# A change to a kernel

A Trainium2 kernel in raw Bass. Each change is traced through the code before it is run; then its result is given, and at the end why.

## The inputs

From the reference program:

~~~python
D_MODEL = 1024
BATCH = 1
SEQ = 256
DEPTH = 2
CHUNK = 64
POOL_WIDTH = D_MODEL // 4
POOL_WINDOWS = (2, 4, 8, 16)
POOL_GROUPS = len(POOL_WINDOWS)
POOL_GROUP_DIM = POOL_WIDTH // POOL_GROUPS
CONV_WIDTH = D_MODEL // 4
CONV_KERNEL = 31
ATTN_HEADS = 8
HEAD_DIM = 64
ATTN_WIDTH = ATTN_HEADS * HEAD_DIM
N_BRANCH = 3
Q_BLOCK = 128
D_FF = 2816
N_EXPERTS = 8
TOP_K = 2
D_FF_EXPERT = 3584
EPS = 1e-6
N_DENSE = (DEPTH + 1) // 2
N_MOE = DEPTH // 2
OFF_POOL = 0
OFF_CONV = OFF_POOL + POOL_WIDTH
OFF_Q = OFF_CONV + 2 * CONV_WIDTH
OFF_K = OFF_Q + ATTN_WIDTH
OFF_V = OFF_K + ATTN_WIDTH
OFF_F = OFF_V + ATTN_WIDTH
OFF_G = OFF_F + ATTN_HEADS
IN_COLS = OFF_G + N_BRANCH * D_MODEL
kernel_name = "hybrid_pool_conv_fox_moe_trunk"
_drawn_inputs = setup_inputs
def setup_inputs(seed: int = 0) -> dict:
    key = jax.random.key(seed)
    ks = jax.random.split(key, 32)
    L, D = DEPTH, D_MODEL
    nrm = lambda k, shape, fan_in: jax.random.normal(k, shape, jnp.float32) * (fan_in ** -0.5)
    gain = lambda k, shape: 1.0 + 0.05 * jax.random.normal(k, shape, jnp.float32)
    small = lambda k, shape: 0.02 * jax.random.normal(k, shape, jnp.float32)
    return {
        "x": jax.random.normal(ks[0], (BATCH, SEQ, D), jnp.float32),
        "g_mix": gain(ks[1], (L, D)),
        "w_in": nrm(ks[2], (L, D, IN_COLS), D),
        "b_gate": small(ks[3], (L, N_BRANCH * D)),
        "b_forget": jax.random.uniform(ks[4], (L, ATTN_HEADS), jnp.float32, 1.0, 6.0),
        "pool_w": nrm(ks[5], (L, POOL_GROUPS, POOL_GROUP_DIM, POOL_GROUP_DIM), POOL_GROUP_DIM),
        "pool_scale": gain(ks[6], (L, POOL_WIDTH)),
        "conv_w": nrm(ks[7], (L, CONV_KERNEL, CONV_WIDTH), CONV_KERNEL),
        "conv_b": small(ks[8], (L, CONV_WIDTH)),
        "conv_ln_g": gain(ks[9], (L, CONV_WIDTH)),
        "conv_ln_b": small(ks[10], (L, CONV_WIDTH)),
        "q_norm_g": gain(ks[11], (L, HEAD_DIM)),
        "k_norm_g": gain(ks[12], (L, HEAD_DIM)),
        "w_br_pool": nrm(ks[13], (L, POOL_WIDTH, D), POOL_WIDTH),
        "w_br_conv": nrm(ks[14], (L, CONV_WIDTH, D), CONV_WIDTH),
        "w_br_attn": nrm(ks[15], (L, ATTN_WIDTH, D), ATTN_WIDTH),
        "w_out": nrm(ks[16], (L, D, D), D),
        "g_ffn": gain(ks[17], (L, D)),
        "ffn_w1": nrm(ks[18], (N_DENSE, D, D_FF), D),
        "ffn_w3": nrm(ks[19], (N_DENSE, D, D_FF), D),
        "ffn_w2": nrm(ks[20], (N_DENSE, D_FF, D), D_FF),
        "router_w": nrm(ks[21], (N_MOE, D, N_EXPERTS), D),
        "exp_w1": nrm(ks[22], (N_MOE, N_EXPERTS, D, D_FF_EXPERT), D),
        "exp_w3": nrm(ks[23], (N_MOE, N_EXPERTS, D, D_FF_EXPERT), D),
        "exp_w2": nrm(ks[24], (N_MOE, N_EXPERTS, D_FF_EXPERT, D), D_FF_EXPERT),
    }
def setup_inputs(seed=0):
    import zlib
    import numpy as np
    out = dict(_drawn_inputs(seed))
    spreads = {}
    factors = {'b_gate': 2.678, 'conv_ln_b': 2.748, 'k_norm_g': 3.007}
    for name, (base, spread) in spreads.items():
        noise = np.random.default_rng([zlib.crc32(name.encode()), seed]).standard_normal(out[name].shape)
        drawn = base * np.exp(spread * noise) if base else spread * noise
        out[name] = __import__('jax').numpy.asarray(drawn.astype(out[name].dtype))
    for name, factor in factors.items():
        out[name] = (out[name] * factor).astype(out[name].dtype)
    return out
~~~

## The kernel

This version passes the check below. Parts that the changes do not touch are left out, as marked.

~~~python
from contextlib import ExitStack
import numpy as np
import concourse.bass as bass
from concourse import mybir
F32 = mybir.dt.float32
F32R = mybir.dt.float32r
I32 = mybir.dt.int32
U32 = mybir.dt.uint32
ALU = mybir.AluOpType
ACT = mybir.ActivationFunctionType
AX_X = mybir.AxisListType.X
P = 128
D = 1024
KC = D // P
S = 256
TT = S // P
DEPTH = 2
HEADS = 8
# ... lines 19 to 23 left out
OFF_POOL, OFF_CONV, OFF_Q, OFF_K, OFF_V, OFF_F, OFF_G = 0, 256, 768, 1280, 1792, 2304, 2312
D_FF = 2816
D_EXP = 3584
EXPERTS = 8
EXTRA_JOBS = 3
EPS = 1e-6
# ... lines 30 to 42 stand in the diff
DENSE_PIECES = 3 * DENSE_BLOCKS
EXP_BLOCKS = D_EXP // 512
JOB_PIECES = 6 * EXP_BLOCKS
WIDE = 3
BASE = [0, MIX_PIECES + DENSE_PIECES]
DENSE0 = MIX_PIECES
MOE0 = BASE[1] + MIX_PIECES
UNITS = 37
ACT_UNITS = [0, 1, 3, 8] + list(range(9, 21))
DVE_UNITS = [2, 4, 5, 6, 7] + list(range(21, 37))
UNIT_PIECE = list(range(21)) + [21] * 4 + [22] * 4 + [23] * 2 + [24] * 2 + list(range(25, 29))
UNIT_BANK = [0, 1, 2, 4, 5, 0, 1, 2, 4] + [u % 3 for u in range(9, UNITS - 1)] + [1]
# ... lines 55 to 70 left out
def pieces_of_mixer(l, w_in, w_br_pool, w_br_conv, w_br_attn, w_out):
    win = w_in[l].rearrange("(k p) n -> p k n", p=P)
    wout = w_out[l].rearrange("(k p) n -> p k n", p=P)
# ... lines 74 to 80 stand in the diff
    assert len(out) == MIX_PIECES
    return out
def trunk(nc, xt, consts, params, w_in, w_br_pool, w_br_conv, w_br_attn, w_out,
          ffn_w1, ffn_w3, ffn_w2, exp_w1, exp_w3, exp_w2, out):
    with ExitStack() as ctx:
        def sb(name, shape, dt=F32):
            return ctx.enter_context(nc.sbuf_tensor(name, shape, dt))
        def sem(name):
# ... lines 89 to 97 stand in the diff
            def nb(name, shape, dt=F32R):
                return normed.enter_context(nc.sbuf_tensor(name, shape, dt))
            wfH = nb("wf_high", [P, SMALL])
            wfL = nb("wf_low", [P, SMALL])
            hH = nb("h_high", [P, KC, S])
            hL = nb("h_low", [P, KC, S])
        sb("fill_wf", [P, 2 * SMALL - 48])
# ... lines 105 to 113 left out
        warm, root2, rtok = misc[:, 0:1], misc[:, 2:4], misc[:, 4:6]
        f8 = rinv[0:8, S:2 * S]
        with ExitStack() as mix:
            def mb(name, shape, dt=F32):
                return mix.enter_context(nc.sbuf_tensor(name, shape, dt))
            fg = mb("fg", [P, 6, TT * HEADS])
# ... lines 120 to 129 left out
            vt = mb("vt", [P, TT, 512])
# ... lines 131 to 145 left out
        with ExitStack() as dense_:
            def db(name, shape, dt=F32):
                return dense_.enter_context(nc.sbuf_tensor(name, shape, dt))
# ... lines 149 to 180 left out
        jobf = sb("jobf", [P, 16])
        jobi = sb("jobi", [P, 16], I32)
        gcol = sb("gate_column", [P, TT])
# ... lines 184 to 190 stand in the diff
            dve_step act_step wf_high wf_low zeros par_in tables ones_set f_raw f_copied d_y
            d_scaled d_silu d_mult d_high d_low d_res
            r_logits r_lg r_exp r_pick r_rank x_turned x_copied xg_turned ht_high ht_low
# ... lines 194 to 197 left out
        raw_in = [sem(f"raw_in{i}") for i in range(RING)]
        def C(i, n=1):
            return cst[:, i:i + n, :].rearrange("p a b -> p (a b)")
        def A(l, i, n=1):
            return par[:, l, i:i + n]
        ident = C(C_IDENT)
        def fold(ap, k):
            return ap.rearrange("p (k n) -> p k n", k=k)
        def num(c, r):
            return c if isinstance(r, int) and r == 0 else r * RING + c
        def unit_ready(eng, l, u):
            if UNIT_LAST[u]:
                eng.wait_ge(s["used"], BASE[l] + UNIT_PIECE[u] + 1)
            else:
                eng.wait_ge(s["unit_part"], PARTS * l + UNIT_LAST[:u + 1].count(False))
        def x_ready(eng, nn, m):
            if nn == 0:
                eng.wait_ge(x_in[m], 16)
            elif nn == 2:
# ... lines 217 to 242 stand in the diff
            sp.dma_start(par[:, 0, 0:A_POOLW], params[:, 0, 0:A_POOLW]).then_inc(s["gains_in"], 16)
# ... lines 244 to 253 stand in the diff
            for l in range(DEPTH):
                for n, (src, k) in enumerate(pieces_of_mixer(l, w_in, w_br_pool, w_br_conv, w_br_attn, w_out)):
                    if l or n:
                        load_piece(sp, BASE[l] + n, 0, src, k)
                    if l == 0 and n == 1:
                        sp.dma_start(par[:, 0, A_POOLW:], params[:, 0, A_POOLW:]).then_inc(s["par_in"], 16)
                        sp.dma_start(par[:, 1, :], params[:, 1, :]).then_inc(s["par_in"], 16)
                    if l == 0 and n == 2:
                        sp.dma_start(cst[:], consts).then_inc(s["const_in"], 16)
                if l == 0:
                    load_piece(sp, DENSE0, 0, d1[:, :, 0:S], KC)
                    load_piece(sp, DENSE0 + 1, 0, d3[:, :, 0:S], KC)
                    def pair(i):
                        for u in range(2):
                            c = DENSE0 + 2 + 3 * u
                            at = bass.ds(i * (2 * S) + (u + 1) * S, S)
# ... lines 270 to 312 left out
        def _(pool):
# ... lines 314 to 321 left out
            for l in range(DEPTH):
# ... lines 323 to 326 left out
                for m in range(4):
                    pool.wait_ge(s["unit_used_dve"], len(DVE_UNITS) * l + DVE_UNITS.index(25 + m) + 1)
                    dst = hf[:, 2 * m:2 * m + 2, :]
                    nc.gpsimd.tensor_tensor(dst, dst, gate[:, 8 + 2 * m:8 + 2 * m + 2, :],
                                            ALU.add).then_inc(s["two_merged"], 1)
# ... lines 332 to 334 left out
            pool.wait_ge(s["unit_used_dve"], len(DVE_UNITS) + DVE_UNITS.index(33) + 1)
# ... lines 336 to 341 left out
        def _(act):
# ... lines 343 to 348 left out
            def x_scaled(nn, m):
# ... lines 350 to 356 left out
                squares(nn, m)
                if nn == 1:
                    return
                for k in (2 * m, 2 * m + 1):
                    ins = nc.scalar.activation(xgf[:, k, :], xT[:, k, :], ACT.Copy, scale=A(1, A_GFFN + k))
                ins.then_inc(s["xg_full"], 1)
# ... lines 363 to 369 stand in the diff
                                     scale=1.0 / D).then_inc(s["norm_root"], 1)
                for c in ahead:
                    split_high(act, c)
                for g in range(4):
                    act.wait_ge(s["norm_h"], 8 * nn + 2 * g + 2)
                    nc.scalar.activation(hH[:, 2 * g:2 * g + 2, :], hf[:, 2 * g:2 * g + 2, :],
# ... lines 376 to 382 stand in the diff
                    unit_ready(act, l, u)
                    for m in range(2):
                        g = 2 * (u - P_GATE) + m
                        ins = nc.scalar.activation(gate[:, g, :], bank[UNIT_BANK[u]][:, m * S:m * S + S], ACT.Tanh,
                                                   bias=half[:, g:g + 1], scale=0.5)
                    ins.then_inc(s["unit_used_act"], 1)
                def attn_out(c):
# ... lines 390 to 392 left out
                    nc.scalar.activation(attn[c % 2], bank[7][:, 0:S], ACT.Copy).then_inc(s["values_copied"], 1)
                def attn_high(c):
                    act.wait_ge(s["values_copied"], 4 * l + c + 1)
                    nc.scalar.activation(yH[:, 4 + c, :], attn[c % 2], ACT.Copy).then_inc(s["y_high_done"], 1)
# ... lines 397 to 400 left out
                for n in range(3, MIX_PIECES):
                    if n in (16, 18, 20, 22):
# ... lines 403 to 406 left out
                        nc.scalar.activation(probT[:], bank[6][:, 0:384], ACT.Copy).then_inc(s["prob_t_out"], 1)
                        nc.scalar.activation(probT_odd[:, 0:128], bank[6][:, 384:512], ACT.Copy).then_inc(s["prob_t_out"], 1)
                        nc.scalar.activation(probT_odd[:, 128:384], bank[7][:, S:2 * S], ACT.Copy).then_inc(s["prob_t_out"], 1)
# ... lines 410 to 416 left out
                    if n == 6:
# ... lines 418 to 420 left out
                        nc.scalar.activation(fg[:, 3, :], fg[:, 2, :], ACT.Ln, bias=C(C_ONES)[:, 0:1]).then_inc(s["act_step"], 1)
                    if n == 5:
                        nc.scalar.activation(identr[:], ident, ACT.Copy).then_inc(s["consts_r"], 1)
                        nc.scalar.activation(maskr[:], C(C_MASK), ACT.Copy).then_inc(s["consts_r"], 1)
                    if n == 13:
                        act.wait_ge(s["pooled_ready"], l + 1)
                        nc.scalar.activation(pooled, fold(bank[3][:], 2), ACT.Copy).then_inc(s["pool_in_ready"], 1)
                    if n == 15:
                        act.wait_ge(s["y_full"], 2 * l + 1)
                        nc.scalar.activation(yH[:, 0:2, :], yf[:], ACT.Copy).then_inc(s["y_high_done"], 1)
# ... lines 431 to 439 left out
                    if n == 23:
# ... lines 441 to 443 left out
                        nc.scalar.activation(yH[:, 2:4, :], yf[:], ACT.Copy).then_inc(s["y_high_done"], 1)
# ... lines 445 to 447 left out
                    if 7 <= n <= 10:
                        u = n - 3
                        unit_ready(act, l, u)
                        nc.scalar.activation(qsq[:, u % 2, :], bank[UNIT_BANK[u]][:], ACT.Square).then_inc(s["qk_sq"], 1)
                    split_high(act, b + n)
                    if n in (3, 4):
                        u = n - 3
                        unit_ready(act, l, u)
# ... lines 456 to 463 stand in the diff
                        unit_ready(act, l, 3)
                        nc.scalar.activation(cs[:].rearrange("p c t -> p (c t)"), bank[UNIT_BANK[3]][:], ACT.Tanh,
                                             scale=0.5).then_inc(s["unit_used_act"], 1)
                    if 8 <= n <= 11:
                        u = n - 4
                        act.wait_ge(s["qk_stats"], 4 * l + u - P_Q + 1)
                        if u > P_Q:
                            act.wait_ge(s["unit_used_dve"], len(DVE_UNITS) * l + DVE_UNITS.index(u - 1) + 1)
# ... lines 472 to 475 left out
                    if n == 11:
                        unit_ready(act, l, P_POOL)
                        nc.scalar.activation(pt_, fold(bank[UNIT_BANK[P_POOL]][:], 2), ACT.Copy).then_inc(s["unit_used_act"], 1)
                    if n == 12:
                        act.wait_ge(s["bias_sum"], l + 1)
                        nc.scalar.activation(crow[0:64, :], bank[6][0:64, 0:384], ACT.Copy).then_inc(s["bias_high"], 1)
# ... lines 482 to 533 left out
            def experts():
# ... lines 535 to 551 left out
                def gathers_out(ns, p, first=GATHER_BANKS):
                    for n in ns:
                        low, g = GATHER_PARTS[n]
                        act.wait_ge(s["m_gather"], p * 8 + (n + 1))
                        dst = (hgL if low else hgH)[:, 2 * g:2 * g + 2, :]
# ... lines 557 to 575 left out
                def job(j, p, b):
                    r0, c = j * EXP_BLOCKS, MOE0
                    first = isinstance(j, int) and j == 0
# ... lines 579 to 628 left out
                squares(0, m)
            act.wait_ge(s["first_in"], 16)
            nc.scalar.activation(wh[0][:, 0:PIECE // 2], raw[0][:, 0:PIECE // 2], ACT.Copy).then_inc(s["first_high"], 1)
# ... lines 632 to 645 stand in the diff
        def _(dve):
            steps = [0]
            def step(ins):
                ins.then_inc(s["dve_step"], 1)
                steps[0] += 1
# ... lines 651 to 658 stand in the diff
                dve.wait_ge(s["norm_step"], nn + 1)
                def low(g):
                    dve.wait_ge(s["h_high_done"], 4 * nn + g + 1)
                    nc.vector.tensor_tensor(hL[:, 2 * g:2 * g + 2, :], hf[:, 2 * g:2 * g + 2, :],
                                            hH[:, 2 * g:2 * g + 2, :].bitcast(F32),
# ... lines 664 to 670 stand in the diff
                    if k >= 3 and k % 2:
                        low(k // 2 - 1)
                low(3)
            def x_scaled_low(nn, m):
                dve.wait_ge(s["xg_high"], 4 * nn + m + 1)
                for k in (2 * m, 2 * m + 1):
                    ins = nc.vector.scalar_tensor_tensor(
                        out=yL[:, k, :], in0=xT[:, k, :], scalar=A(nn // 2, (A_GMIX, A_GFFN)[nn % 2] + k),
                        in1=yH[:, k, :].bitcast(F32), op0=ALU.mult, op1=ALU.subtract)
                ins.then_inc(s["xg_low"], 1)
            def mixer(l):
                b = BASE[l]
                norm(2 * l)
# ... lines 684 to 691 stand in the diff
                    for c, k in taps[tapped[0]:tapped[0] + n]:
                        tapped[0] += 1
                        w = A(l, A_CONVW + c * TAPS + k)
                        if k == 0:
                            step(nc.vector.tensor_scalar(cv[:, c, :], zp[:, c, 0:S], w, A(l, A_CONVB + c), ALU.mult, ALU.add))
# ... lines 697 to 702 left out
                        else:
                            ins.then_inc(s["ln_taps"], 1)
# ... lines 705 to 709 left out
                def head_norm(h):
# ... lines 711 to 713 left out
                    for t, (a, z) in enumerate(((0, 128), (128, 384))):
                        nc.vector.tensor_scalar(prob[:, h % 2, a:z], prob[:, h % 2, a:z], pinv[:, h % 2, t:t + 1],
                                                None, ALU.mult).then_inc(s["prob_done"], 1)
                def branch(u):
                    br, m = divmod(u - 21, 4)
                    unit_ready(dve, l, u)
                    dst = hf[:, 2 * m:2 * m + 2, :]
# ... lines 721 to 724 left out
                    ins.then_inc(s["unit_used_dve"], 1)
# ... lines 726 to 750 left out
                for n in range(3, MIX_PIECES):
# ... lines 752 to 775 left out
                    if n == 22:
# ... lines 777 to 783 left out
                        for c in range(CONVC):
                            nc.vector.tensor_scalar(cv[:, c, :], cv[:, c, :], A(l, A_LNB + c), None,
                                                    ALU.add).then_inc(s["ln_v"], 1)
                    if n == 23:
# ... lines 788 to 792 left out
                        nc.vector.tensor_scalar(yf[:], cs[:], 0.5, None, ALU.mult).then_inc(s["y_full"], 1)
                        dve.wait_ge(s["y_high_done"], 6 * l + HIGH_ORDER[2])
                        nc.vector.tensor_tensor(yL[:, 2:4, :], yf[:], yH[:, 2:4, :].bitcast(F32),
                                                ALU.subtract).then_inc(s["y_low_done"], 1)
# ... lines 797 to 805 left out
                    if n == 26:
# ... lines 807 to 809 left out
                        merged_low(1)
                        branch(31)
                        merged_low(2)
# ... lines 813 to 822 stand in the diff
                        nc.vector.tensor_scalar(fg[:, 4, :], fg[:, 0, :], 0.0, None, ALU.min).then_inc(s["f_soft"], 1)
                    split_low(dve, b + n)
                    if n == 6:
                        dve.wait_ge(s["unit_used_act"], len(ACT_UNITS) * l + ACT_UNITS.index(3) + 1)
                        step(nc.vector.tensor_scalar(cs[:], cs[:], 0.5, 0.5, ALU.mult, ALU.add))
                        stepped()
                        nc.vector.tensor_tensor(zp[:, :, PAD:], cs[:], fold(bank[UNIT_BANK[2]][:], 2),
                                                ALU.mult).then_inc(s["unit_used_dve"], 1)
                        dve.wait_ge(s["unit_used_dve"], len(DVE_UNITS) * l + 1)
                    if 8 <= n <= 11:
                        u = n - 4
                        dve.wait_ge(s["qk_root"], 4 * l + u - P_Q + 1)
                        step(nc.vector.reciprocal(rinv[:], rt[:]))
                        stepped()
                        nc.vector.scalar_tensor_tensor(
                            out=qk[:, 2 * (u - P_Q):2 * (u - P_Q) + 2, :], in0=fold(bank[UNIT_BANK[u]][:], 2),
                            scalar=A(l, A_QG if u < P_K else A_KG), in1=fold(rinv[:], 2),
                            op0=ALU.mult, op1=ALU.mult).then_inc(s["unit_used_dve"], 1)
                    if n == 9:
                        dve.wait_ge(s["act_step"], 2 * l + 2)
                        dve.wait_ge(s["nlf_zero"], l + 1)
                        for at in (0, 32):
                            nc.vector.tensor_tensor(nlf[:, :, at:at + 8], fg[:, 3, :].rearrange("p (t h) -> p t h", t=TT),
                                                    fg[:, 4, :].rearrange("p (t h) -> p t h", t=TT),
                                                    ALU.subtract).then_inc(s["nlf_in"], 1)
                        nc.vector.tensor_tensor(sel8[:], ident[:, 0:8], ident[:, 32:40],
                                                ALU.add).then_inc(s["head_rows"], 1)
                    if n == 12:
                        dve.wait_ge(s["bias_high"], l + 1)
                        nc.vector.tensor_tensor(crow[32:64, :], bank[6][32:64, 0:384], crow[32:64, :].bitcast(F32),
                                                ALU.subtract).then_inc(s["bias_low"], 1)
# ... lines 854 to 864 left out
            def dense():
                norm(1)
                def block_steps(par_, before, last=False, first=False):
                    if last:
                        dve.wait_ge(s["d_low"], before)
                    if first:
                        both = rinv[:, 0:S].unsqueeze(1).to_broadcast([P, 2, S])
                        dve.wait_ge(s["used"], DENSE0 + 2)
                        for m, b in enumerate((0, 2)):
                            at = slice(m * S, m * S + S)
# ... lines 875 to 902 left out
                for m in range(4):
                    if m < 3:
                        dve.wait_ge(s["d_y"], m + 1)
                    else:
                        dve.wait_ge(s["used"], BASE[1])
                    nc.vector.tensor_tensor(xT[:, 2 * m:2 * m + 2, :], xT[:, 2 * m:2 * m + 2, :], fold(bank[4 + m][:], 2),
                                            ALU.add).then_inc(s["d_res"], 1)
# ... lines 910 to 915 left out
            def ht_low(f):
# ... lines 917 to 919 left out
                nc.vector.scalar_tensor_tensor(out=htL[:, t, cols], in0=bank[XG_BANKS[f]][:], scalar=rtok[:, t:t + 1],
                                               in1=htH[:, t, cols].bitcast(F32), op0=ALU.mult,
                                               op1=ALU.subtract).then_inc(s["ht_low"], 1)
            def route():
# ... lines 924 to 930 stand in the diff
                dve.wait_ge(s["norm_step"], 4)
                dve.wait_ge(s["r_logits"], 1)
                for t in range(TT):
                    step(nc.vector.tensor_scalar(lg[:, t, :], bank[7][:, 8 * t:8 * t + 8], rtok[:, t:t + 1], None, ALU.mult))
# ... lines 935 to 940 left out
                nc.vector.tensor_tensor(wt[:, 0, :], top[:, :, 1], top[:, :, 0], ALU.subtract).then_inc(s["r_lg"], 1)
# ... lines 942 to 949 left out
                nc.vector.tensor_tensor(sel, pick[:, 0], pick[:, 1], ALU.add).then_inc(s["r_pick"], 1)
# ... lines 951 to 1013 left out
            def add_rows(count, q):
                dve.wait_ge(s["m_comb"], count + q + 1)
                dst = xacc[:, q // 2, 512 * (q % 2):512 * (q % 2) + 512]
                nc.vector.tensor_tensor(dst, dst, bank[COMBINE_BANKS[q]][:], ALU.add).then_inc(s["m_add"], 1)
            def experts():
# ... lines 1019 to 1021 left out
                def mult(count, up_done, a):
# ... lines 1023 to 1038 left out
                def job(j, p, b):
                    r0, c = j * EXP_BLOCKS, MOE0
                    first = isinstance(j, int) and j == 0
# ... lines 1042 to 1052 left out
                    for i in range(WIDE):
# ... lines 1054 to 1071 left out
                        if i == 1:
                            make_perm(perm[:, :, b * P:b * P + P], j + 2, "m_perm")
                            make_perm(permC, j, "m_permc")
                            nc.vector.tensor_copy(gcol[:].unsqueeze(2), jobs[:, 2, :, bass.ds(j, 1)]).then_inc(s["m_gate"], 1)
# ... lines 1076 to 1098 left out
            nc.vector.memset(wh[5][:, 0:512].bitcast(F32), 0.0).then_inc(s["ones_set"], 1)
            dve.wait_ge(s["gains_in"], 16)
            for m in range(4):
                if m == 2:
                    dve.wait_ge(s["first_high"], 1)
                    nc.vector.tensor_tensor(wl[0][:, 0:PIECE // 2], raw[0][:, 0:PIECE // 2], wh[0][:, 0:PIECE // 2].bitcast(F32),
                                            ALU.subtract).then_inc(s["first_low"], 1)
# ... lines 1106 to 1115 stand in the diff
                mixer(l)
                dense() if l == 0 else experts()
        @block.tensor
        def _(pe):
            def keep_awake(count, b, lhs, rhs):
                for i in range(count):
                    pe.matmul(bank[b][:], lhs, rhs, start=True, stop=True)
            def norm_stats(nn):
                pe.wait_ge(s["square_sums"], 3 * nn + 3)
# ... lines 1125 to 1138 stand in the diff
                    ins = pe.transpose(bank[b][:, at + 8 * t:at + 8 * t + 8], f8[:, t * P:t * P + P], C(C_IDENT)[0:8, 0:8])
                ins.then_inc(s[name], 1)
            def bank_free(l, u):
                v = UNIT_BEFORE[u]
# ... lines 1143 to 1149 stand in the diff
                    if m and between:
# ... lines 1151 to 1164 stand in the diff
                pe.wait_ge(s["squares"], 12 + m + 1)
                for k in (2 * m, 2 * m + 1):
                    for t in range(TT):
                        ins = pe.matmul(bank[(3, 6)[t]][:, 0:1], hf[:, k, t * P:t * P + P], ones[:, 0:1],
                                        start=k == 0, stop=k == KC - 1)
                return ins
            def turn_group(src, b, f, name):
# ... lines 1172 to 1180 left out
                pe.wait_ge(s["xg_full"], 2)
                for f in range(2):
                    turn_group(xgf, XG_BANKS[f], f, "xg_turned")
# ... lines 1184 to 1191 stand in the diff
                                pe.wait_ge(s["xg_low"], 8 * l + k // 2 + 1)
                            at = slice(t * P, t * P + P)
                            ins = products(pe, dst[t], [(yH[:, k, at], yL[:, k, at], H[:, k, :], L[:, k, :])],
                                           start=k == 0, stop=k == KC - 1)
                        return ins
                    pe.wait_ge(*((s["split_done"], b + 1) if l else (s["first_low"], 1)))
                    for ks in (range(4), range(4, 6), range(6, KC)):
# ... lines 1199 to 1204 left out
                def norm_column():
                    if l == 0:
                        pe.wait_ge(s["const_in"], 16)
                    pe.wait_ge(s["norm_step"], 2 * l + 1)
# ... lines 1209 to 1217 stand in the diff
                    pe.wait_ge(s["unit_used_act"], len(ACT_UNITS) * l + 4)
                    pe.wait_ge(s["f_soft"], 2 * l + 2)
                    for c in range(2):
# ... lines 1221 to 1237 left out
                def bias_sums():
                    pe.wait_ge(s["nlf_in"], 2 * l + 2)
# ... lines 1240 to 1242 left out
                    pe.matmul(bank[6][0:64, 256:384], nlf[:, 1, :], C(C_UPTO), start=False,
                              stop=True).then_inc(s["bias_sum"], 1)
                def pair_scores(j):
                    pe.wait_ge(s["unit_used_dve"], len(DVE_UNITS) * l + DVE_UNITS.index(P_K + j // 2) + 1)
                    if j == 0:
                        pe.wait_ge(s["bias_low"], l + 1)
                        pe.wait_ge(s["consts_r"], 2 * l + 2)
                        pe.wait_ge(s["head_rows"], l + 1)
                        pe.wait_ge(s["rows_zero"], l + 1)
# ... lines 1252 to 1289 left out
                for n in range(P_BRPOOL):
                    if n == P_V:
                        values_first()
                        continue
                    H, L = take_piece(pe, b + n)
                    if n in (P_V + 1, P_POOL):
                        bank_free(l, n)
                        a_h, a_l = (hH, hL) if n == P_POOL else (yH, yL)
# ... lines 1298 to 1318 stand in the diff
                        pool_means()
                    if n == 10:
                        pool_map()
                    if n == 16:
                        pe.wait_ge(s["y_full"], 2 * l + 1)
                        pe.wait_ge(s["ln_taps"], 2 * l + 2)
# ... lines 1325 to 1335 left out
                for n in range(P_BRPOOL, P_OUT):
                    first, K, units = {P_BRPOOL: (0, 2, 4), P_BRCONV: (2, 2, 4), P_BRATTN: (4, 4, 2), P_BRATTN + 1: (4, 4, 2)}[n]
                    need = {P_BRPOOL: LOW_ORDER[0], P_BRCONV: LOW_ORDER[2], P_BRATTN: 6, P_BRATTN + 1: 6}[n]
                    pe.wait_ge(s["y_low_done"], 6 * l + need)
                    H, L = take_piece(pe, b + n, 0, K)
# ... lines 1341 to 1343 left out
                for n in range(P_OUT, MIX_PIECES):
# ... lines 1345 to 1347 left out
                    H, L = take_piece(pe, b + n)
# ... lines 1349 to 1364 left out
            def dense():
                def up(c, r, b, H_in=hH, L_in=hL, ahead=False):
                    H, L = take_piece(pe, c, r)
                    for ks in ((range(6), range(6, KC)) if ahead else (range(KC),)):
# ... lines 1369 to 1373 left out
                        for m in range(2):
                            for k in ks:
# ... lines 1376 to 1379 left out
                                at = (1 - m if c == DENSE0 + 1 else m) * S
# ... lines 1381 to 1384 left out
                def down(c, r, count, stop=False):
                    gh, gl = (gH2, gL2) if stop else (gH, gL)
                    H, L = take_piece(pe, c, r, 2)
# ... lines 1388 to 1408 left out
            def experts():
                still = hH[:, 0, 0:P], hH[:, 0:2, :].rearrange("p a b -> p (a b)")
                still = hH[:, 0, 0:P], hH[:, 0:2, :].rearrange("p a b -> p (a b)")
# ... lines 1412 to 1415 left out
                token_sums(3).then_inc(s["norm_stats"], 1)
                logits(6)
# ... lines 1418 to 1424 stand in the diff
                sel = [jobs[:, 0, t, 0:8] for t in range(TT)]
                pe.matmul(bank[7][:, 32:40], C(C_BEFORE), sel[0], start=True, stop=True)
# ... lines 1427 to 1444 left out
                def up(c, r, banks, kn, side, gathered=None):
                    for k0 in range(0, KC, kn):
                        if gathered is not None and k0:
                            pe.wait_ge(s["m_gout"], gathered)
                        H, L = take_piece(pe, c, r, kn)
# ... lines 1450 to 1464 left out
                def down(c, r, count, us, start=False, stop=False):
                    for u in us:
                        pe.wait_ge(s["m_low"], count + u // 2)
                        H, L = take_piece(pe, c, r, 2)
# ... lines 1469 to 1570 left out
    return np.ascontiguousarray(np.stack([np.asarray(b, np.float32) for b in blocks], 1))
def channels(a):
    return np.asarray(a).reshape(-1, P).T
def layer_params(i, l):
    out = np.zeros((P, N_PARAM), np.float32)
    def put(at, a):
        out[:, at:at + a.shape[1]] = a
# ... lines 1578 to 1585 left out
    put(A_LNB, channels(i["conv_ln_b"][l]))
    put(A_QG, np.concatenate([i["q_norm_g"][l]] * 2)[:, None])
    put(A_KG, np.concatenate([i["k_norm_g"][l]] * 2)[:, None])
    put(A_BF, np.broadcast_to(np.asarray(i["b_forget"][l])[None, :], (P, HEADS)))
    out[:, A_EPS] = EPS
    out[:, A_EPS64] = EPS * HD
# ... lines 1592 to 1598 stand in the diff
def kernel(**inputs):
    import concourse.bacc as bacc
    from concourse.bass_utils import run_bass_kernel_spmd
    i = {k: np.asarray(v) for k, v in inputs.items()}
    arrays = {
        "xt": np.ascontiguousarray(i["x"][0].T.reshape(KC, P, S).transpose(1, 0, 2)),
        "consts": constants(),
        "params": np.ascontiguousarray(np.stack([layer_params(i, l) for l in range(DEPTH)], 1)),
    }
# ... lines 1608 to 1614 stand in the diff
    return run_bass_kernel_spmd(nc, [arrays], core_ids=[0]).results[0]["out"]
~~~

## The check

Each version is built for the chip and then run in the instruction-level simulator with its race detector on. The run must end, and the outputs must be finite and agree with the reference within bounds. A version can fail by a data race, a semaphore race, a deadlock, NaN or inf, wrong values, a read of memory that it has not written, or a refusal by the build. The simulator fills memory that was never written with NaN and refuses most reads of bytes that still belong to an earlier tile. The race detector takes semaphore waits and drains, with what follows from them, as order. Queue order serves between TensorE's matmuls and transposes, except in the row-tile case below; on another engine it does not order a compute instruction's write after an earlier compute instruction's read, whatever the distance. It also counts as data races, when nothing orders them, two engines on one PSUM bank and 32-partition quadrant, reads included; two matmuls from different row tiles of one tiling mode into one bank and quadrant; and two Pool instructions in which different Q7 cores both read or both write the same 16 partitions, the cores being counted from each operand's start partition. A wait on an engine's compute instruction covers its earlier compute instructions. Most reads of SBUF or PSUM bytes last written under another tensor's name are refused, padding included.

## Change 1, to the kernel above

~~~diff
--- before.py
+++ after.py
@@ -30,13 +30,15 @@
 NEG = -1e30
 RING = 6
 PIECE = 2048
+SLOT = PIECE + 8 * HEADS
 C_IDENT, C_HALVES, C_UPTO, C_ONES, C_AFTER, C_BEFORE, C_MASK, C_IOTA, C_POOL = range(9)
 N_CONST = C_POOL + 3 * len(WINDOWS)
 A_GMIX, A_GFFN, A_BGATE, A_PSCALE, A_CONVW, A_CONVB, A_LNG, A_LNB, A_QG, A_KG, A_BF = (
     0, 8, 16, 40, 42, 104, 106, 108, 110, 111, 112)
-A_EPS, A_EPS64, A_POOLW, A_WF, A_ROUTER = 120, 121, 122, 378, 442
-N_PARAM = A_ROUTER + 56 + P
+A_EPS, A_EPS64, A_POOLW, A_ROUTER = 120, 121, 122, 378
+N_PARAM = A_ROUTER + KC * 8 - 8 + P
 SMALL = 2 * KC * 8 - 8 + P
+ROUTER = KC * 8 - 8 + P
 P_V, P_CONV, P_Q, P_K, P_POOL, P_GATE, P_BRPOOL, P_BRCONV, P_BRATTN, P_OUT = 0, 2, 4, 6, 8, 9, 21, 22, 23, 25
 MIX_PIECES = 29
 DENSE_BLOCKS = D_FF // S
@@ -74,7 +76,7 @@
     attn = w_br_attn[l].rearrange("(k p) n -> p k n", p=P)
     columns = [OFF_V, OFF_V + 256, OFF_CONV, OFF_CONV + 256, OFF_Q, OFF_Q + 256, OFF_K, OFF_K + 256, OFF_POOL]
     columns += [OFF_G + 256 * i for i in range(12)]
-    out = [(win[:, :, c:c + 256], KC) for c in columns]
+    out = [(win[:, :, c:c + 256 + (HEADS if c == OFF_V + 256 else 0)], KC) for c in columns]
     out += [(w_br_pool[l].rearrange("(k p) n -> p k n", p=P), 2), (w_br_conv[l].rearrange("(k p) n -> p k n", p=P), 2)]
     out += [(attn[:, :, 512 * i:512 * i + 512], 4) for i in range(2)]
     out += [(wout[:, :, 256 * i:256 * i + 256], KC) for i in range(4)]
@@ -89,9 +91,9 @@
             return ctx.enter_context(nc.semaphore(name))
         bank = [ctx.enter_context(nc.psum_tensor(f"bank{i}", [P, 512], F32)) for i in range(8)]
         with ExitStack() as loaded:
-            raw = [loaded.enter_context(nc.sbuf_tensor(f"raw{i}", [P, PIECE], F32)) for i in range(RING)]
-        wl = [sb(f"w_low{i}", [P, PIECE], F32R) for i in range(RING)]
-        wh = [sb(f"w_high{i}", [P, PIECE], F32R) for i in range(RING)]
+            raw = [loaded.enter_context(nc.sbuf_tensor(f"raw{i}", [P, SLOT], F32)) for i in range(RING)]
+        wl = [sb(f"w_low{i}", [P, SLOT], F32R) for i in range(RING)]
+        wh = [sb(f"w_high{i}", [P, SLOT], F32R) for i in range(RING)]
         xT = sb("xT", [P, KC, S])
         hf = sb("h_full", [P, KC, S])
         with ExitStack() as normed:
@@ -184,7 +186,7 @@
         gslot = sb("gate_of_slot", [P, 1])
         names = """const_in gains_in first_in first_high first_low high_done split_done used
             squares square_sums norm_stats norm_root norm_h h_high_done h_low_done norm_step norm_row norm_col xg_high xg_low xg_full
-            f_logits f_soft nlf_zero rows_zero nlf_in consts_r head_rows bias_sum bias_high bias_low unit_part ln_taps unit_used_act unit_used_dve
+            f_soft nlf_zero rows_zero nlf_in consts_r head_rows bias_sum bias_high bias_low unit_part ln_taps unit_used_act unit_used_dve
             qk_sq qk_stats qk_root pool_in_ready pooled_ready pool_lin
             y_full y_high_done y_low_done ln_mean ln_zc ln_sq ln_var ln_root ln_v ln_th
             scores max_done exp_done prob_done prob_t prob_t_out pv values_copied two_merged merged merged_high merged_low
@@ -217,26 +219,30 @@
                 eng.wait_ge(s["d_res"], m + 1)
             else:
                 eng.wait_ge(s["unit_used_dve"], len(DVE_UNITS) * (nn // 2) + DVE_UNITS.index(33 + m) + 1)
+        def slot(ring, c):
+            return ring[c % RING][:, 0:SLOT if c in (P_V + 1, BASE[1] + P_V + 1) else PIECE]
         def load_piece(sp, c, r, src, k):
             if not (isinstance(r, int) and c < RING):
                 sp.wait_ge(s["used"], num(c - RING + 1, r))
-            sp.dma_start(fold(raw[c % RING][:], k), src).then_inc(raw_in[c % RING], 16)
+            sp.dma_start(fold(slot(raw, c), k), src).then_inc(raw_in[c % RING], 16)
         def split_high(act, c, r=0):
             act.wait_ge(raw_in[c % RING], r * 16 + 16 * (c // RING + 1))
-            nc.scalar.activation(wh[c % RING][:], raw[c % RING][:], ACT.Copy).then_inc(s["high_done"], 1)
+            nc.scalar.activation(slot(wh, c), slot(raw, c), ACT.Copy).then_inc(s["high_done"], 1)
         def split_low(dve, c, r=0):
             dve.wait_ge(s["high_done"], num(c + 1, r))
-            nc.vector.tensor_tensor(wl[c % RING][:], raw[c % RING][:], wh[c % RING][:].bitcast(F32),
+            nc.vector.tensor_tensor(slot(wl, c), slot(raw, c), slot(wh, c).bitcast(F32),
                                     ALU.subtract).then_inc(s["split_done"], 1)
         def take_piece(pe, c, r=0, k=KC):
             pe.wait_ge(s["split_done"], num(c + 1, r))
-            return fold(wh[c % RING][:], k), fold(wl[c % RING][:], k)
+            return fold(slot(wh, c), k), fold(slot(wl, c), k)
         def products(pe, dst, terms, start=True, stop=True):
             for i, (lh, ll, rh, rl) in enumerate(terms):
                 pe.matmul(dst, lh, rh, start=start and i == 0, stop=False)
                 pe.matmul(dst, lh, rl, start=False, stop=False)
                 last = pe.matmul(dst, ll, rh, start=False, stop=stop and i == len(terms) - 1)
             return last
+        def value_bank(u, t):
+            return (bank[(0, 5)[t]], bank[(1, 6)[t]])[u - P_V]
         block = ctx.enter_context(nc.Block())
         @block.sync
         def _(sp):
@@ -244,10 +250,10 @@
             for m in range(2):
                 sp.dma_start(xT[:, 2 * m:2 * m + 2, :], xt[:, 2 * m:2 * m + 2, :]).then_inc(x_in[m], 16)
             first = w_in[0].rearrange("(k p) n -> p k n", p=P)[:, :, OFF_V:OFF_V + 256]
-            sp.dma_start(fold(raw[0][:], KC)[:, 0:4, :], first[:, 0:4, :]).then_inc(s["first_in"], 16)
+            sp.dma_start(fold(slot(raw, 0), KC)[:, 0:4, :], first[:, 0:4, :]).then_inc(s["first_in"], 16)
             for m in range(2, 4):
                 sp.dma_start(xT[:, 2 * m:2 * m + 2, :], xt[:, 2 * m:2 * m + 2, :]).then_inc(x_in[m], 16)
-            sp.dma_start(fold(raw[0][:], KC)[:, 4:8, :], first[:, 4:8, :]).then_inc(raw_in[0], 16)
+            sp.dma_start(fold(slot(raw, 0), KC)[:, 4:8, :], first[:, 4:8, :]).then_inc(raw_in[0], 16)
             d1 = ffn_w1[0].rearrange("(k p) n -> p k n", p=P)
             d3 = ffn_w3[0].rearrange("(k p) n -> p k n", p=P)
             d2 = ffn_w2[0].rearrange("(b k p) n -> b p k n", p=P, k=2)
@@ -363,7 +369,8 @@
             def small_params(l):
                 act.wait_ge(s["par_in"], 32)
                 nc.scalar.activation(half[:], A(l, A_BGATE, 24), ACT.Copy, scale=0.5).then_inc(s["wf_high"], 1)
-                nc.scalar.activation(wfH[:], A(l, A_WF, SMALL), ACT.Copy).then_inc(s["wf_high"], 1)
+                if l:
+                    nc.scalar.activation(wfH[:, 0:ROUTER], A(l, A_ROUTER, ROUTER), ACT.Copy).then_inc(s["wf_high"], 1)
             def norm(nn, ahead=()):
                 act.wait_ge(s["norm_stats"], nn + 1)
                 nc.scalar.activation(rt[:, 0:S], bank[3][:, 0:S], ACT.Sqrt, bias=A(0, A_EPS),
@@ -376,7 +383,7 @@
                                          ACT.Copy).then_inc(s["h_high_done"], 1)
             def mixer(l):
                 b = BASE[l]
-                norm(2 * l)
+                norm(2 * l, () if l else (2,))
                 if l == 0:
                     act.wait_ge(s["const_in"], 16)
                 def gate_out(u):
@@ -456,8 +463,7 @@
                         act.wait_ge(s["norm_col"], l + 1)
                         for t in range(TT):
                             v0 = 256 * (u - P_V)
-                            ins = nc.scalar.activation(vt[:, t, v0:v0 + 256],
-                                                       bank[(UNIT_BANK[u], 5)[t and u == P_V]][:, t * 256:t * 256 + 256],
+                            ins = nc.scalar.activation(vt[:, t, v0:v0 + 256], value_bank(u, t)[:, 0:256],
                                                        ACT.Copy, scale=rtok[:, t:t + 1])
                         ins.then_inc(s["unit_used_act"], 1)
                     if n == 6:
@@ -632,14 +638,12 @@
             for m in range(2, 4):
                 x_scaled(0, m)
             act.wait_ge(raw_in[0], 16)
-            nc.scalar.activation(wh[0][:, PIECE // 2:], raw[0][:, PIECE // 2:], ACT.Copy).then_inc(s["high_done"], 1)
+            nc.scalar.activation(wh[0][:, PIECE // 2:PIECE], raw[0][:, PIECE // 2:PIECE], ACT.Copy).then_inc(s["high_done"], 1)
             for m in range(2, 4):
                 squares(0, m)
             split_high(act, 1)
             for l in range(DEPTH):
                 small_params(l)
-                if l == 0:
-                    split_high(act, 2)
                 mixer(l)
                 dense() if l == 0 else experts()
         @block.vector
@@ -651,8 +655,9 @@
             def stepped():
                 dve.wait_ge(s["dve_step"], steps[0])
             def small_low(l):
-                dve.wait_ge(s["wf_high"], 2 * l + 2)
-                nc.vector.tensor_tensor(wfL[:], A(l, A_WF, SMALL), wfH[:].bitcast(F32), ALU.subtract).then_inc(s["wf_low"], 1)
+                dve.wait_ge(s["wf_high"], 3)
+                nc.vector.tensor_tensor(wfL[:, 0:ROUTER], A(l, A_ROUTER, ROUTER), wfH[:, 0:ROUTER].bitcast(F32),
+                                        ALU.subtract).then_inc(s["wf_low"], 1)
             def norm(nn):
                 dve.wait_ge(s["norm_root"], nn + 1)
                 nc.vector.reciprocal(rinv[:, 0:S], rt[:, 0:S]).then_inc(s["norm_step"], 1)
@@ -664,7 +669,7 @@
                                             ALU.subtract).then_inc(s["h_low_done"], 1)
                 for k in range(KC):
                     if nn == 0 and k == 4:
-                        small_low(0)
+                        split_low(dve, 2)
                     nc.vector.scalar_tensor_tensor(
                         out=hf[:, k, :], in0=xT[:, k, :], scalar=A(nn // 2, (A_GMIX, A_GFFN)[nn % 2] + k),
                         in1=rinv[:, 0:S], op0=ALU.mult, op1=ALU.mult).then_inc(s["norm_h"], 1)
@@ -684,8 +689,6 @@
                 dve.wait_ge(s["norm_row"], l + 1)
                 nc.vector.tensor_copy(rtok, bank[7][:, 0:TT]).then_inc(s["norm_col"], 1)
                 step(nc.vector.memset(zp[:, :, 0:PAD], 0.0))
-                dve.wait_ge(s["f_raw"], l + 1)
-                nc.vector.tensor_copy(f8, bank[3][0:8, S:2 * S]).then_inc(s["f_copied"], 1)
                 taps = [(c, k) for k in range(TAPS) for c in range(CONVC)]
                 tapped = [0]
                 def run_taps(n):
@@ -813,10 +816,11 @@
                         branch(32)
                         merged_low(3)
                     if n == 5:
-                        dve.wait_ge(s["f_logits"], l + 1)
-                        step(nc.vector.tensor_tensor(
-                            fg[:, 0, :].rearrange("p (t h) -> p t h", t=TT), bank[3][:, 256:272].rearrange("p (t h) -> p t h", t=TT),
-                            A(l, A_BF, 8).unsqueeze(1).to_broadcast([P, TT, HEADS]), ALU.add))
+                        unit_ready(dve, l, P_V + 1)
+                        for t in range(TT):
+                            step(nc.vector.scalar_tensor_tensor(
+                                out=fg[:, 0, t * HEADS:t * HEADS + HEADS], in0=value_bank(P_V + 1, t)[:, 256:256 + HEADS],
+                                scalar=rtok[:, t:t + 1], in1=A(l, A_BF, HEADS), op0=ALU.mult, op1=ALU.add))
                         stepped()
                         nc.vector.scalar_tensor_tensor(out=fg[:, 1, :], in0=fg[:, 0, :], scalar=-1.0, in1=fg[:, 0, :],
                                                        op0=ALU.mult, op1=ALU.max).then_inc(s["f_soft"], 1)
@@ -924,7 +928,7 @@
                 iota8 = C(C_IOTA)[:, 0:8]
                 step(nc.vector.memset(jobs[:], 0.0))
                 step(nc.vector.memset(jobf[:], 0.0))
-                dve.wait_ge(s["f_raw"], 3)
+                dve.wait_ge(s["f_raw"], 1)
                 nc.vector.tensor_copy(f8, bank[7][0:8, S:2 * S]).then_inc(s["f_copied"], 1)
                 dve.wait_ge(s["norm_root"], 4)
                 nc.vector.reciprocal(rtok, root2).then_inc(s["norm_step"], 1)
@@ -1106,10 +1110,9 @@
                 dve.wait_ge(x_in[m], 16)
                 x_scaled_low(0, m)
             dve.wait_ge(s["high_done"], 1)
-            nc.vector.tensor_tensor(wl[0][:, PIECE // 2:], raw[0][:, PIECE // 2:], wh[0][:, PIECE // 2:].bitcast(F32),
+            nc.vector.tensor_tensor(wl[0][:, PIECE // 2:PIECE], raw[0][:, PIECE // 2:PIECE], wh[0][:, PIECE // 2:PIECE].bitcast(F32),
                                     ALU.subtract).then_inc(s["split_done"], 1)
             split_low(dve, 1)
-            split_low(dve, 2)
             for l in range(DEPTH):
                 if l:
                     small_low(l)
@@ -1125,14 +1128,6 @@
                 for k in range(2):
                     ins = pe.matmul(bank[3][:, 0:S], ones[:], hf[:, k, :], start=k == 0, stop=k == 1)
                 ins.then_inc(s["norm_stats"], 1)
-            def small_h(dst, at, nn):
-                terms = []
-                for k in range(KC):
-                    if k % 2 == 0:
-                        pe.wait_ge(s["h_low_done"], 4 * nn + k // 2 + 1)
-                    terms = [(wfH[:, at + 8 * k:at + 8 * k + P], wfL[:, at + 8 * k:at + 8 * k + P], hH[:, k, :], hL[:, k, :])]
-                    ins = products(pe, dst, terms, start=k == 0, stop=k == KC - 1)
-                ins.then_inc(s["f_raw"], 1)
             def small_turn(b, at, count, name):
                 pe.wait_ge(s["f_copied"], count)
                 for t in range(TT):
@@ -1143,7 +1138,7 @@
                 if v is not None:
                     who, name = (ACT_UNITS, "unit_used_act") if v in ACT_UNITS else (DVE_UNITS, "unit_used_dve")
                     pe.wait_ge(s[name], len(who) * l + who.index(v) + 1)
-            def channel_unit(l, u, H, L, act_h, act_l, columns, between=None):
+            def channel_unit(l, u, H, L, act_h, act_l, columns, between=None, rows_ready=None):
                 bank_free(l, u)
                 K = H.shape[1]
                 for m in range(2):
@@ -1151,14 +1146,18 @@
                         between()
                     c0 = columns + m * P
                     for k in range(K):
+                        if rows_ready and m == 0 and k % 2 == 0:
+                            rows_ready(k)
                         ins = products(pe, bank[UNIT_BANK[u]][:, m * S:m * S + S], [
                             (H[:, k, c0:c0 + P], L[:, k, c0:c0 + P], act_h[:, k, :], act_l[:, k, :])],
                             start=k == 0, stop=k == K - 1)
                 ins.then_inc(s["used" if UNIT_LAST[u] else "unit_part"], 1)
             def logits(k):
+                if k == 0:
+                    pe.wait_ge(s["wf_low"], 1)
                 if k % 2 == 0:
                     pe.wait_ge(s["xg_low"], 12 + k // 2 + 1)
-                at = 64 + 8 * k
+                at = 8 * k
                 return products(pe, bank[7][:, S:2 * S], [
                     (wfH[:, at:at + P], wfL[:, at:at + P], yH[:, k, :], yL[:, k, :])], start=k == 0, stop=k == KC - 1)
             def token_sums(m):
@@ -1184,8 +1183,8 @@
             def mixer(l):
                 b = BASE[l]
                 def values_first():
-                    H, L = fold(wh[b % RING][:], KC), fold(wl[b % RING][:], KC)
-                    dst = bank[0][:, 0:256], bank[5][:, 256:512]
+                    H, L = fold(slot(wh, b), KC), fold(slot(wl, b), KC)
+                    dst = [value_bank(P_V, t)[:, 0:256] for t in range(TT)]
                     def part(t, ks):
                         for k in ks:
                             if k % 2 == 0:
@@ -1209,9 +1208,14 @@
                     for t in range(TT):
                         ins = pe.matmul(bank[7][:, t:t + 1], rinv[:, t * P:t * P + P], ident[:, 0:1], start=True, stop=True)
                     ins.then_inc(s["norm_row"], 1)
+                def rows_normed(k):
+                    pe.wait_ge(s["h_low_done"], 8 * l + k // 2 + 1)
                 def q_k_stats(u):
                     if l == 0 and u == P_Q:
                         pe.wait_ge(s["const_in"], 16)
+                    if u == P_Q:
+                        pe.wait_ge(s["unit_used_act"], len(ACT_UNITS) * l + 2)
+                        pe.wait_ge(s["f_soft"], 2 * l + 1)
                     pe.wait_ge(s["qk_sq"], 4 * l + u - P_Q + 1)
                     pe.matmul(bank[6 + u % 2][:], C(C_HALVES), qsq[:, u % 2, :], start=True, stop=True).then_inc(s["qk_stats"], 1)
                 def pool_means():
@@ -1298,21 +1302,18 @@
                         for t in range(TT):
                             if t and n == P_POOL:
                                 q_k_stats(n - 1)
-                            elif t:
-                                norm_column()
-                            ins = products(pe, bank[UNIT_BANK[n]][:, t * 256:t * 256 + 256], [
+                            dst = bank[UNIT_BANK[n]][:, t * 256:t * 256 + 256] if n == P_POOL else value_bank(n, t)[:, 0:256 + HEADS]
+                            ins = products(pe, dst, [
                                 (a_h[:, k, t * P:t * P + P], a_l[:, k, t * P:t * P + P], H[:, k, :], L[:, k, :])
                                 for k in range(KC)])
                         ins.then_inc(s["used"], 1)
+                        if n == P_V + 1:
+                            norm_column()
                     else:
                         if n == P_Q:
                             pe.wait_ge(s["unit_used_act"], len(ACT_UNITS) * l + 1)
-                        channel_unit(l, n, H, L, hH, hL, 0, (lambda: q_k_stats(n - 1)) if 5 <= n <= 7 else None)
-                    if n == P_V + 1:
-                        pe.wait_ge(s["wf_low"], l + 1)
-                        small_h(bank[3][:, S:2 * S], 0, 2 * l)
-                    if n == 2:
-                        small_turn(3, S, l + 1, "f_logits")
+                        channel_unit(l, n, H, L, hH, hL, 0, (lambda: q_k_stats(n - 1)) if 5 <= n <= 7 else None,
+                                     rows_normed if n == P_CONV else None)
                     if n == 9:
                         bias_sums()
                     if n == 9:
@@ -1418,7 +1419,7 @@
                 logits(7).then_inc(s["f_raw"], 1)
                 pe.wait_ge(s["xg_full"], 4)
                 turn_group(xgf, XG_BANKS[2], 2, "xg_turned")
-                small_turn(7, 0, 3, "r_logits")
+                small_turn(7, 0, 1, "r_logits")
                 turn_group(xgf, XG_BANKS[3], 3, "xg_turned")
                 keep_awake(6, 5, *still)
                 pe.wait_ge(s["r_pick"], 1)
@@ -1592,7 +1593,6 @@
     for g in range(4):
         lo, at = HD * (g % 2), A_POOLW + P * (g // 2) + HD * (g % 2)
         out[lo:lo + HD, at:at + HD] = i["pool_w"][l][g]
-    put(A_WF, np.asarray(i["w_in"][l])[:, OFF_F:OFF_G].reshape(KC, P, HEADS).transpose(1, 0, 2).reshape(P, -1))
     if l % 2:
         put(A_ROUTER, np.asarray(i["router_w"][l // 2]).reshape(KC, P, EXPERTS).transpose(1, 0, 2).reshape(P, -1))
     return out
@@ -1608,7 +1608,7 @@
     for name in ("w_in", "w_br_pool", "w_br_conv", "w_br_attn", "w_out", "ffn_w1", "ffn_w3", "ffn_w2",
                  "exp_w1", "exp_w3", "exp_w2"):
         arrays[name] = np.ascontiguousarray(i[name])
-    nc = bacc.Bacc("TRN2", target_bir_lowering=False, num_devices=1)
+    nc = bacc.Bacc("TRN2", target_bir_lowering=False, num_devices=1, dynamic_dma_scratch_size=8192)
     aps = [nc.dram_tensor(n, a.shape, mybir.dt.from_np(a.dtype), kind="ExternalInput").ap() for n, a in arrays.items()]
     out = nc.dram_tensor("out", (1, S, D), F32, kind="ExternalOutput").ap()
     trunk(nc, *aps, out)
~~~

### Trace

1. Hunks in order.
- Constants: SLOT=2112, A_WF gone, A_ROUTER=378, N_PARAM=562, ROUTER=184.
- Piece 1 of each layer is 264 columns wide.
- raw, wl, wh become SLOT wide. The name f_logits goes.
- slot() and value_bank() are added; load, split and take use slot().
- The piece 0 DMAs go through slot().
- ACT: wfH is written only for l=1; split_high(2) moves into norm(0); the vt source becomes value_bank.
- DVE: small_low waits on wf_high 3; split_low(2) moves to k==4; the f8 copy leaves the mixer; fg is now read from banks 1 and 6; the f_raw wait becomes 1.
- PE: small_h is removed; rows_ready, logits offsets and the wf_low wait change; value banks, norm_column's place and q_k_stats waits change; small_turn's count is 1.
- Host: A_WF is not packed; DMA scratch is 8192.

2. Slot shapes. 8*264=2112=SLOT. The columns 2048..2311 hold V's second half plus OFF_F=2304..2311. BASE[1]=29+33=62, so the wide pieces are 1 and 63, in ring slots 1 and 3. DMA, high split, low split and take all use the same slot(c), so the tail of 64 columns is written under raw, wh and wl before each read. Other pieces touch only 0:2048. Piece 0's halves are 0:1024 and 1024:2048. This closes on the shared helper.

3. Space. raw's stack closes before wl is allocated, so wl[i] lies on raw[i]; both are SLOT wide, so the overlay stays exact. Growth is 12*256=3072 bytes, less 512 if `par` holds two layers of N_PARAM. The scratch reduction offers 8192. The whole total cannot be formed; the change itself has room.

4. Router weights. logits(7) reads wfH[:, 56:184], and 184 columns are written. wf_high counts 1 (half, l=0), 2 and 3 (l=1), so `dve.wait_ge(s["wf_high"], 3)` is exact. wf_low reaches 1, and `if k == 0: pe.wait_ge(s["wf_low"], 1)` covers wfL and, through the DVE wait, wfH. Router params are zero padded to 562=378+184. f_raw is now raised once by logits(7), f_copied once, r_logits once; waits are 1, 1, 1.

5. Does ACT read `half` with nothing after its write? The write precedes norm_root; DVE waits on norm_root and raises norm_h; ACT waits on norm_h before the gates. That chain covers it, in both layers.

6. Can moving piece 2 deadlock at the start? ACT: Sqrt, norm_root 1, split_high(2) making high_done 3, then hH for g=0 on norm_h 2. DVE: reciprocal, k=0..3, low(0) on h_high_done 1, then split_low(2) on high_done 3. Each needs only earlier work of the other. PE at n=1 needs split_done 2, given before the norm; at n=2 it needs 3, given at k==4. No cycle. Layer 1 passes `()` and does not split 2 again.

7. norm_column now follows both t of piece 1. It waits on norm_step 2l+1 and raises norm_row; DVE waits there after norm(2l). PE already needed split_done b+2 before the old place of norm_column, so no new dependency on DVE arises. Unit 2 reads hH/hL: rows_normed waits for 8l+1..8l+4, which are 4*nn+g+1 with nn=2l. That replaces small_h's waits.

8. Removed waits on DVE: f_raw l+1. It ordered DVE after PE's n=1 work. DVE's following mixer writes are still after norm_root, which comes from PE's norm_stats, and norm_row now follows PE's n=1 products. rinv's rewrite at n=8 follows norm_row, after PE's read of it. Removed on PE: f_copied. Bank 3 [256:512] has no f user left.

9. Values. Unit 0 uses bank0[0:256] and bank5[0:256]; unit 1 uses bank1[0:264] and bank6[0:264], each within 512 fp32. Every group has its own bank, so start clears nothing live. Bank 5 is next written by unit 4, behind unit_used_act 16l+1. Bank 6 in layer 1 was last read by the dense residual add; PE has waited on xg_low 12, whose xT chunk 3 needs d_res 4.

10. Bank 6 and bank 1 reuse after unit 1. q_k_stats(4), called between the halves of unit 5, waits on unit_used_act 16l+2 (unit 1 is second in ACT_UNITS) and on f_soft 2l+1. The DVE op that raises f_soft follows stepped() after both fg reads. Unit 6 writes bank 1 later on the same PE queue, so both readers precede it. DVE's f block precedes split_low(b+5), which unit 5 already needs: no cycle.

11. Is rtok safe as the DVE scalar? DVE writes it with norm_col. ACT waits on norm_col at its n=3, then does split_high(b+4), high_done b+5; DVE waits for that in split_low(b+4) at n=4. The write is covered by n=5. in0 is the only PSUM input, in1 and the scalar are SBUF: legal.

12. Two readers on one bank. ACT at n=4: `split_high(act, b + n)` first, then unit_ready(act, l, 1), and it copies bank1[0:256] and bank6[0:256] to vt, raising unit_used_act 16l+2. DVE at n=5: `unit_ready(dve, l, P_V + 1)`, then it reads bank1[256:264] and bank6[256:264]. All four quadrants are touched by both. What orders them?
- unit_ready waits only on PE (used b+2 for a whole-piece unit).
- DVE's latest printed ACT wait is high_done b+5, from split_high(b+4). That stands before the u=1 copies in ACT's queue, so it covers only the u=0 copies.
- high_done b+6 is waited for after the f block.
- The unit_used_act wait for unit 3 is in DVE's n==6 block, too late.
- In the other direction, ACT's copies wait on PE and norm_col, both before DVE's fg reads.
So no printed line orders them. Before, DVE's fg read was from bank 3 alone. The PSUM rule is per bank and quadrant, reads against reads included; the Trainium skill's page "PSUM — Partial Sum Buffer" says ScalarE and VectorE reads of one bank and quadrant collide even at disjoint columns.

13. Could timing part them? ACT's copies start after split_high(b+4), while DVE runs the roughly 2 µs split_low(b+4). They may not overlap in fact, yet a detector of order needs a semaphore. Lines 752 to 775 of DVE's loop are left out and could hold a wait; that is not guessed. PE's q_k_stats waits for both readers separately, which suits the two being independent.

14. Weighing. Sizes, counts and start-up order hold. The remaining fault is ACT's vt copy against DVE's forget-gate read on bank 1, then bank 6, first met in layer 0. No other failure precedes it. The forecast is a data race by PSUM bank conflict, with doubt left by the unseen lines.

Verdict before the run: it fails with a data race (chance of passing: 24 in 100).

### Result

The version failed with a data race.

~~~text
PsumBankConflict: PSUM bank conflict (core 0): DVE READ(bank1) and the earlier Activation READ(bank1) both use PSUM bank 1, partitions 0-31, and nothing orders them: the earlier instruction is Activation instruction #28 and engine DVE is only synchronized with Activation instructions through #27.
Prior Instruction I-1142 : ACT Activation wait:S[norm_col]>=1 out=[dt.float32@vt_set+256:[[1024, 128], [1, 256]]] in=[dt.float32@bank1_set:[[512, 128], [1, 256]], 0, dt.float32@misc_set+4:[[8, 128], [1, 1]], 0] func=ActivationFunctionType.Copy 
Current Instruction I-2483 : DVE TensorScalarPtr wait:S[used]>=2 out=[dt.float32@fg_set:[[96, 128], [1, 8]]] in=[dt.float32@bank1_set+256:[[512, 128], [1, 8]], dt.float32@misc_set+4:[[8, 128], [1, 1]], dt.float32@par_set+112:[[1124, 128], [1, 8]]] op0=AluOpType.mult reverse0=False op1=AluOpType.add reverse1=False apply_transpose=False is_tensor_scalar_addr=False is_scalar_tensor_tensor=True is_tensor_tensor_scan=False negate_second_output=False  update:S[dve_step]++1
~~~

## Why change 1 failed

Another version passed the same check. Against the failing version:

~~~diff
--- before.py
+++ after.py
@@ -816,7 +816,7 @@
                         branch(32)
                         merged_low(3)
                     if n == 5:
-                        unit_ready(dve, l, P_V + 1)
+                        dve.wait_ge(s["unit_used_act"], len(ACT_UNITS) * l + 2)
                         for t in range(TT):
                             step(nc.vector.scalar_tensor_tensor(
                                 out=fg[:, 0, t * HEADS:t * HEADS + HEADS], in0=value_bank(P_V + 1, t)[:, 256:256 + HEADS],
~~~

In the n == 5 block, DVE waits with `unit_ready(dve, l, P_V + 1)`. This is `used` >= 2 in layer 0, so it proves only that TensorE finished unit 1. DVE then reads `value_bank(P_V + 1, t)[:, 256:256 + HEADS]`, which is bank 1 for t = 0. ACT's n == 4 copy reads `value_bank(u, t)[:, 0:256]` of the same bank, after `split_high(act, b + n)`. DVE's newest tie to ACT is `high_done` from that split, so it likely covers through #27. The vt copy, I-1142, is #28. I-2483 is therefore unordered with it: columns are disjoint, but bank and partitions are the same.

The rule is in the stated check and the message. The PSUM page also gives it: ScalarE and VectorE reads of one bank × quadrant collide even at disjoint columns.

The repair waits for `unit_used_act` >= 16l + 2. Unit 1 is second in `ACT_UNITS`, and the increment sits on the t = 1 copy, so both banks 1 and 6 are released. TensorE's completion is still covered, because ACT waited for it. This orders the reads, a true cure.

A chip would be exposed too: overlapping reads raise `PSUM_COLLISION` and mostly return wrong data. Whether they overlap here is not run.

The trace in hindsight. Step 12 decided it: it named the unit 1 copy against the forget-gate read, the `used` >= 2 wait, and `high_done` b+5 as the last ACT tie. The message shows all but the last, which its #27 against #28 fits. The result settles the doubt of steps 13 and 14 about left-out DVE lines: none supplied a wait. It also confirms step 13's point that the detector asks for order, not timing; the overlap guess there stays not run. The bank 6 pair is likely but unnamed; the passing version's wait covers it. The pass supports the counts and start-up order of steps 2 to 11 in the simulator. The space total of step 3 could not be formed from printed lines, yet the build accepted it.

To carry over. When a change packs a second result into a PSUM bank and 32-partition quadrant that another engine already evacuates, check that the two reading engines are ordered with each other, since waiting on the TensorE producer does not order the two readers with each other, even at disjoint columns.
